# A change to a kernel

A Trainium2 kernel in raw Bass. Each change is traced through the code before it is run; then its result is given, and at the end why.

## The inputs

From the reference program:

~~~python
D_MODEL = 1024
BATCH = 1
SEQ = 2048
DEPTH = 1
D_INNER = 2 * D_MODEL
ATTN_HEADS = 16
ATTN_HEAD_DIM = 64
D_ATTN = ATTN_HEADS * ATTN_HEAD_DIM
DILATED_PATTERNS = ((128, 1), (512, 4), (2048, 16))
ATTN_BLOCK = 128
D_SSM = D_INNER - D_ATTN
SSM_HEAD_DIM = 64
SSM_HEADS = D_SSM // SSM_HEAD_DIM
SSM_GROUPS = 2
D_STATE = 128
CONV_K = 4
CHUNK = 128
D_CONV = D_SSM + 2 * SSM_GROUPS * D_STATE
D_IN_PROJ = 4 * D_ATTN + D_SSM + D_CONV + SSM_HEADS
NORM_EPS = 1e-6
DT_MIN = 1e-3
DT_MAX = 1e-1
kernel_name = 'hymba_dilated_attn_mamba2_hybrid'
_drawn_inputs = setup_inputs
def setup_inputs(seed: int = 0) -> dict:
    key = jax.random.key(seed)
    ks = jax.random.split(key, 12)
    f32 = jnp.float32
    x = jax.random.normal(ks[0], (BATCH, SEQ, D_MODEL), f32)
    norm_pre_w = 1.0 + 0.1 * jax.random.normal(ks[1], (DEPTH, D_MODEL), f32)
    w_in = jax.random.normal(ks[2], (DEPTH, D_MODEL, D_IN_PROJ), f32) * D_MODEL ** -0.5
    conv_w = jax.random.normal(ks[3], (DEPTH, CONV_K, D_CONV), f32) * CONV_K ** -0.5
    conv_b = 0.02 * jax.random.normal(ks[4], (DEPTH, D_CONV), f32)
    dt0 = jnp.exp(jax.random.uniform(ks[5], (DEPTH, SSM_HEADS), f32, math.log(DT_MIN), math.log(DT_MAX)))
    dt_bias = dt0 + jnp.log(-jnp.expm1(-dt0))
    a_log = jnp.log(jax.random.uniform(ks[6], (DEPTH, SSM_HEADS), f32, 1.0, 16.0))
    d_skip = 1.0 + 0.1 * jax.random.normal(ks[7], (DEPTH, SSM_HEADS), f32)
    ssm_norm_w = 1.0 + 0.1 * jax.random.normal(ks[8], (DEPTH, D_SSM), f32)
    w_out = jax.random.normal(ks[9], (DEPTH, D_INNER, D_MODEL), f32) * D_INNER ** -0.5
    norm_post_w = 1.0 + 0.1 * jax.random.normal(ks[10], (DEPTH, D_MODEL), f32)
    return {'x': x, 'norm_pre_w': norm_pre_w, 'w_in': w_in, 'conv_w': conv_w, 'conv_b': conv_b,
            'dt_bias': dt_bias, 'a_log': a_log, 'd_skip': d_skip, 'ssm_norm_w': ssm_norm_w,
            'w_out': w_out, 'norm_post_w': norm_post_w}
def setup_inputs(seed=0):
    import zlib
    import numpy as np
    out = dict(_drawn_inputs(seed))
    spreads = {}
    factors = {'conv_b': 2.979}
    for name, (base, spread) in spreads.items():
        noise = np.random.default_rng([zlib.crc32(name.encode()), seed]).standard_normal(out[name].shape)
        drawn = base * np.exp(spread * noise) if base else spread * noise
        out[name] = __import__('jax').numpy.asarray(drawn.astype(out[name].dtype))
    for name, factor in factors.items():
        out[name] = (out[name] * factor).astype(out[name].dtype)
    return out
~~~

## The kernel

This version passes the check below. Parts that the changes do not touch are left out, as marked.

~~~python
from contextlib import ExitStack
import numpy as np
import concourse.bass as bass
from concourse import mybir
ALU = mybir.AluOpType
ACT = mybir.ActivationFunctionType
F32 = mybir.dt.float32
F32R = mybir.dt.float32r
I32 = mybir.dt.int32
P = 128
SEQ = 2048
D_MODEL = 1024
HEADS = 16
HEAD_DIM = 64
# ... lines 15 to 17 left out
SSM_GROUPS = 2
HEADS_PER_GROUP = SSM_HEADS // SSM_GROUPS
D_STATE = 128
CONV_K = 4
CHUNK = 128
# ... lines 23 to 26 left out
BANK = 512
KT = D_MODEL // P
TB = SEQ // BANK
TT = SEQ // P
BIG = 1e30
LN2 = float(np.log(2.0))
FT = (D_PROJ - SSM_HEADS) // P
V_COL, G_COL, Z_COL = 2 * D_ATTN, 3 * D_ATTN, 4 * D_ATTN
# ... lines 35 to 39 left out
CONVOLVED = "xbc"
# ... lines 41 to 49 left out
def segment_steps(eng, step):
    previous = None
    for kind, a, b in SEGMENTS:
        step(kind, a, previous)
        if b - a > 1:
            with eng.Fori(a + 1, b) as pair:
                step(kind, pair, kind)
# ... lines 57 to 62 stand in the diff
            return ctx.enter_context(nc.sbuf_tensor(name, shape, dt))
        def sem(name):
            return ctx.enter_context(nc.semaphore(name))
# ... lines 66 to 71 left out
        fm = [sb(f"fm{b}", [P, SEQ]) for b in range(2)]
        conv_in = sb("conv_in", [P, CONV_K - 1 + SEQ])
        half_tanh = sb("half_tanh", [P, SEQ])
        tok = sb("tok_tile", [P, TT, P])
# ... lines 76 to 85 left out
        mm = [ctx.enter_context(nc.psum_tensor(f"mm{i}", [P, BANK], F32)) for i in range(TB)]
        turn = [ctx.enter_context(nc.psum_tensor(f"turn{i}", [P, BANK], F32)) for i in range(4)]
# ... lines 88 to 118 left out
        tok_view = dram["tok"].rearrange("(n p) f -> p n f", p=P)
        def is_first(pair):
            return isinstance(pair, int) and pair == 0
        def is_last(pair):
            return isinstance(pair, int) and pair == PAIRS - 1
# ... lines 124 to 129 stand in the diff
            if previous is not None and previous in TURNED:
                eng.wait_ge(turned, (before_pair(TURNED, previous, pair - 1) * 2 + b + 1) * TB)
        def turned_in(kind, pair, previous):
# ... lines 133 to 140 left out
        with nc.Block() as block:
            @block.sync
            def _(sp):
                def load_w(pair, b):
                    if not is_first(pair):
# ... lines 146 to 177 left out
                def store_turned(kind, pair, b):
                    sp.wait_ge(tok_made, (turn_index(kind, pair, b) + 1) * TB)
                    sp.dma_start(tok_view[:, :, bass.ds((pair * 2 + b) * P, P)], tok[:, :, :]).then_inc(tok_out, 16)
                segment_steps(sp, step)
                sp.wait_ge(dt_made, TB)
                sp.dma_start(dram["dt"], fm[0][0:SSM_HEADS, :]).then_inc(dt_out, 16)
# ... lines 184 to 188 left out
            def _(pool):
# ... lines 190 to 192 left out
                pool.affine_select(out=ident[:, :], in_=ident[:, :], compare_op=ALU.not_equal, fill=1.0,
                                   base=0, pattern=[[-1, P]], channel_multiplier=1).then_inc(consts_made, 1)
# ... lines 195 to 203 left out
            def _(act):
                def split_high(pair, b):
                    act.wait_ge(w_landed[b], (pair + 1) * 16)
                    if not is_first(pair):
                        act.wait_ge(product[TB - 1], pair * 2 + b - 1)
                    act.activation(w_hi[b][:, :, :], w_raw[b][:, :, :], ACT.Copy).then_inc(w_hi_made[b], 1)
                def square(i):
# ... lines 211 to 214 left out
                    act.activation(root[:, i:i + 1], sum_sq[:, i:i + 1], ACT.Sqrt, bias=eps[:, 0:1],
                                   scale=1.0 / D_MODEL).then_inc(rooted, 1)
                def read_product(kind, pair, b, tb, previous):
                    act.wait_ge(product[tb], pair * 2 + b + 1)
# ... lines 219 to 226 stand in the diff
                           .then_inc(gate_tanh, 1)
                    else:
                        if tb == 0 and (b == 1 or previous in CONVOLVED):
                            act.wait_ge(conv_step, (before_pair(CONVOLVED, kind, pair) * 2 + b) * CONV_K)
                        if tb == 0 and kind == "x" and b == 0:
                            act.wait_ge(padded, 1)
                        lo = CONV_K - 1 + tb * BANK
                        act.activation(conv_in[:, lo:lo + BANK], mm[tb][:, :], ACT.Copy).then_inc(read_out[tb], 1)
# ... lines 235 to 241 left out
                for i in range(TT):
                    if i + 1 < TT:
                        square(i + 1)
                    for h in range(2):
                        act.wait_ge(u_turned, 2 * i + h + 1)
                        act.activation(u_hi[:, h * 4:h * 4 + 4, i * P:(i + 1) * P],
                                       turn[2 * (i % 2) + h][:, :].rearrange("p (k t) -> p k t", t=P),
                                       ACT.Copy).then_inc(u_hi_made, 1)
# ... lines 250 to 258 left out
                def step(kind, pair, previous):
                    if is_first(pair):
                        return
                    for b in range(2):
# ... lines 263 to 266 left out
                        if kind in CONVOLVED:
                            done = before_pair(CONVOLVED, kind, pair) * 2 + b + 1
                            act.wait_ge(conv_step, done * CONV_K)
                            act.activation(half_tanh[:, :], fm[b][:, :], ACT.Tanh).then_inc(conv_tanh, 1)
                segment_steps(act, step)
                act.wait_ge(fm_out[0], 16 * total_pairs(STORED))
                for tb in range(TB):
                    act.wait_ge(product[tb], FT + 1)
                    act.activation(fm[0][0:SSM_HEADS, block_cols(tb)], mm[tb][0:SSM_HEADS, :],
                                   ACT.Copy).then_inc(dt_made, 1)
            @block.vector
            def _(dve):
                def normalise(i):
# ... lines 280 to 284 left out
                    dve.scalar_tensor_tensor(out=u_tok[i % 2], in0=x_tok[i % 2], scalar=inv_rms[:, i:i + 1],
                                             in1=w_row, op0=ALU.mult, op1=ALU.mult).then_inc(normed, 1)
# ... lines 287 to 296 left out
                dve.wait_ge(normed, TT)
# ... lines 298 to 312 left out
                def convolve(kind, pair, b, previous):
# ... lines 314 to 325 left out
                    dve.scalar_tensor_tensor(out=fm[b][:, :], in0=half_tanh[:, :], scalar=1.0, in1=fm[b][:, :],
                                             op0=ALU.add, op1=ALU.mult).then_inc(fm_made[b], 1)
# ... lines 328 to 346 left out
            def _(pe):
                def multiply(pair, b, tb):
# ... lines 349 to 351 left out
                    if not (is_first(pair) and b == 0):
                        pe.wait_ge(read_out[tb], t)
                    for k in range(KT):
                        pe.matmul(mm[tb][:, :], w_hi[b][:, k, :], u_hi[:, k, block_cols(tb)], start=(k == 0), stop=False)
                        pe.matmul(mm[tb][:, :], w_hi[b][:, k, :], u_lo[:, k, block_cols(tb)], start=False, stop=False)
                        last = pe.matmul(mm[tb][:, :], w_lo[b][:, k, :], u_hi[:, k, block_cols(tb)],
                                         start=False, stop=(k == KT - 1))
                    last.then_inc(product[tb], 1)
                def turn_tile(kind, pair, b):
                    n = turn_index(kind, pair, b)
                    pe.wait_ge(fm_made[b], pair + 1)
                    for q in range(TB):
                        if not (isinstance(n, int) and n == 0):
                            pe.wait_ge(tok_made, (n - 1) * TB + q + 1)
                        for i in range(4):
                            tt = 4 * q + i
                            last = pe.transpose(turn[q][:, i * P:(i + 1) * P], fm[b][:, tt * P:(tt + 1) * P],
                                                ident[:, :])
                        last.then_inc(turned, 1)
                pe.wait_ge(consts_made, 3)
                for i in range(TT):
                    pe.wait_ge(normed, i + 1)
                    for h in range(2):
                        if i >= 2:
                            pe.wait_ge(u_lo_made, 2 * (i - 2) + h + 1)
                        for k in range(4):
                            last = pe.transpose(turn[2 * (i % 2) + h][:, k * P:(k + 1) * P],
                                                u_tok[i % 2][:, (h * 4 + k) * P:(h * 4 + k + 1) * P], ident[:, :])
                        last.then_inc(u_turned, 1)
                    if i in EARLY:
                        b, tb = EARLY[i]
                        pe.wait_ge(u_lo_made, 2 * (tb + 1) * TB)
                        multiply(0, b, tb)
                pe.wait_ge(u_lo_made, 2 * TT)
# ... lines 386 to 388 left out
                rows = (CONV_K + 1) * n_conv
                pe.transpose(turn[0][:, 0:rows], tap_rows[:, :], ident[0:rows, 0:rows]).then_inc(taps_turned, 1)
                def step(kind, pair, previous):
                    for b in range(2):
                        if not is_first(pair):
                            for tb in range(TB):
                                multiply(pair, b, tb)
                        for k, r, bb in turned_in(kind, pair, previous):
                            if bb == 1 - b:
                                if kind == "v" and isinstance(pair, int):
                                    pe.wait_ge(taps_halved, 1)
                                turn_tile(k, r, bb)
# ... lines 401 to 409 stand in the diff
GROUP = 8
WIDE = HEAD_DIM + 2
def attend(nc, dram, dt_bias, a_log, cum_tok, dt_tok):
    with ExitStack() as ctx:
        def sb(name, shape, dt=F32):
            return ctx.enter_context(nc.sbuf_tensor(name, shape, dt))
        def sem(name):
# ... lines 417 to 423 stand in the diff
        k_high = [sb(f"k_high{b}", [P, SEQ], F32R) for b in range(2)]
        k_rest = [sb(f"k_rest{b}", [P, SEQ], F32R) for b in range(2)]
        g = sb("g", [P, SEQ])
        v_nat = [sb(f"v_nat{b}", [P, TT, HEAD_DIM]) for b in range(2)]
        v_cls = [sb(f"v_cls{b}", [P, CLASS_UNITS, HEAD_DIM]) for b in range(2)]
        masked = [sb(f"masked{r}", [P, BANK]) for r in range(RING)]
        probs = [sb(f"probs{r}", [P, BANK]) for r in range(RING)]
        probs_t = [sb(f"probs_t{r}", [P, BANK]) for r in range(RING)]
        dist, rem = masked[0][:, :].bitcast(I32), masked[1][:, :].bitcast(I32)
        count, near = masked[2], masked[3]
        cls_out = [sb(f"cls_out{b}", [P, CLASS_UNITS, WIDE]) for b in range(2)]
        cls_nat = [sb(f"cls_nat{b}", [P, TT, WIDE]) for b in range(2)]
        nat_out = [sb(f"nat_out{b}", [P, TT, HEAD_DIM]) for b in range(2)]
        nat_min = [sb(f"nat_min{b}", [P, TT]) for b in range(2)]
        nat_sum = [sb(f"nat_sum{b}", [P, TT]) for b in range(2)]
        both_min = sb("both_min", [P, TT])
# ... lines 440 to 444 left out
        scale = sb("scale", [P, 2, TT])
        part_a = sb("part_a", [P, TT, HEAD_DIM])
        part_b = sb("part_b", [P, TT, HEAD_DIM])
        merged = sb("merged", [P, TT, 2, HEAD_DIM])
        gated = sb("gated", [P, SEQ])
# ... lines 450 to 454 left out
        dt, cum = (merged[:, 0:TT // 2, :, :].rearrange("p a b c -> p (a b c)")[:, i * SEG_LEN:(i + 1) * SEG_LEN]
# ... lines 456 to 458 left out
        ps_s = [ctx.enter_context(nc.psum_tensor(f"ps_s{i}", [P, BANK], F32)) for i in range(S_BANKS)]
        ps_t = [ctx.enter_context(nc.psum_tensor(f"ps_t{i}", [P, BANK], F32)) for i in range(2)]
        ps_o = [ctx.enter_context(nc.psum_tensor(f"ps_o{i}", [P, BANK], F32)) for i in range(2)]
        ps_x = ctx.enter_context(nc.psum_tensor("ps_x", [P, BANK], F32))
        made = sem("made")
        masks_made = sem("masks_made")
        raw_in = {x: sem(f"{x}_in") for x in "qk"}
        high_made = {x: sem(f"{x}_high_made") for x in "qk"}
        split = {x: sem(f"{x}_split") for x in "qk"}
        v_in = [sem(f"v_in{b}") for b in range(2)]
        g_in = sem("g_in")
        scored = sem("scored")
# ... lines 471 to 478 left out
        x_read = sem("x_read")
# ... lines 480 to 495 left out
        class Unit:
            def __init__(self, p):
                self.b, self.s = divmod(p, UNITS)
                self.group = self.s // GROUP
# ... lines 500 to 507 stand in the diff
                    self.sum = cls_out[self.b][:, self.s, HEAD_DIM:HEAD_DIM + 1]
                else:
# ... lines 510 to 518 stand in the diff
                self.width = self.blocks * P
        STEPS = 2 * UNITS
        unit = [Unit(p) for p in range(STEPS)]
        GATE_STEP = {16: 0, 20: 1, 24: 2, 28: 3}
        MERGE_STEP = 3
        DT_TURN_STEP = 16
        HIGH_STEPS = {5 + 2 * i: (x, i % 4) for i, x in enumerate("qqqqkkkk")}
# ... lines 526 to 532 left out
        def is_first(pair):
            return is_int(pair, 0)
# ... lines 535 to 548 left out
        def copy_probs(eng, pair, p, copy):
            u, base = unit[p], pair * STEPS
            eng.wait_ge(probs_turned, base + p + 1)
            wait(eng, weighed, base + p - RING + 1)
            copy(probs_t[p % RING][:, 0:u.width], ps_t[p % 2][:, 0:u.width]).then_inc(probs_t_made[p % 2], 1)
        def high_of(x, b, n):
            cols = slice(n * BANK, (n + 1) * BANK)
            return (q_parts if x == "q" else k_high)[b][:, cols], raw[x][:, cols]
        def take_rest(eng, x, b):
# ... lines 558 to 560 left out
            else:
                ins = eng.tensor_tensor(k_rest[b][:, :], raw[x][:, :], k_high[b][:, :].bitcast(F32), ALU.subtract)
            ins.then_inc(split[x], 1)
        def merge(eng, head, b):
            eng.wait_ge(scales_made, head + 1)
            wait(eng, merge_part, head * 3)
            for j, (dst, src) in enumerate(((part_a, nat_out[b][:, :, :]), (part_b, cls_nat[b][:, :, 0:HEAD_DIM]))):
                eng.tensor_tensor(dst[:, :, :], src, scale[:, j, :].unsqueeze(2).broadcast_to([P, TT, HEAD_DIM]),
                                  ALU.mult).then_inc(merge_part, 1)
# ... lines 570 to 573 left out
        last_banks = [ps_x] + ps_s
        with nc.Block() as block:
            @block.sync
# ... lines 577 to 583 stand in the diff
                        for rows in (slice(0, HEAD_DIM), slice(HEAD_DIM, P)):
                            sp.dma_start(raw[x][rows, :], feat[bass.ds(head * HEAD_DIM + at, HEAD_DIM), :])\
                              .then_inc(raw_in[x], 16)
                def relayout(head, b):
                    sp.wait_ge(group_out, head * (UNITS // GROUP) + CLASS_UNITS // GROUP)
                    rows = P // CLASSES
                    for c in range(CLASSES):
                        for j in range(CLASSES):
                            sp.dma_start(cls_nat[b][c:P:CLASSES, j:TT:CLASSES, :],
                                         cls_out[b][j * rows:(j + 1) * rows, c:CLASS_UNITS:CLASSES, :])\
                              .then_inc(relaid, 16)
                def load_head(head, b, is_last=False):
                    wait(sp, weighed, (head - 1) * UNITS)
                    cols = bass.ds(head * HEAD_DIM + V_COL, HEAD_DIM)
# ... lines 598 to 604 stand in the diff
                        load_qk(head + 1)
                    if b == 1:
                        wait(sp, x_read, (head - 1) * (TB // 2) + 1)
                        sp.dma_start(g[:, :], feat[bass.ds((head - 1) * HEAD_DIM + G_COL, P), :]).then_inc(g_in, 16)
# ... lines 609 to 622 left out
                for n in range(TB):
                    sp.wait_ge(x_read, (HEADS // 2 - 1) * TB + n + 2)
                    cols = slice(n * BANK, (n + 1) * BANK)
                    sp.dma_start(dram["attn"][D_ATTN - P:D_ATTN, cols], gated[:, cols]).then_inc(last_out, 16)
                sp.wait_ge(last_out, 16 * TB)
# ... lines 628 to 643 stand in the diff
                def store(pair):
                    pool.wait_ge(x_read, (pair + 1) * TB + 1)
                    pool.dma_start(dram["attn"][bass.ds(pair * P, P), :], gated[:, :]).then_inc(stored, 16)
                def head_turn(head, b, has_before=True, has_next=True):
                    if has_before:
                        merge(pool, head - 1, 1 - b)
                    if has_next:
                        wait(pool, scored, head * UNITS)
                        if has_before:
                            pool.wait_ge(merge_part, head * 3)
                        for x in "qk":
                            pool.wait_ge(high_made[x], (head + 2) * TB)
                            take_rest(pool, x, 1 - b)
                            if x == "q":
                                pool.wait_ge(split[x], head + 2)
                head_turn(0, 0, has_before=False)
                pool.wait_ge(cum_made, 1)
                pool.dma_start(dram["cum"].rearrange(by_segment, s=SEGS), cum).then_inc(stored, 16)
                pool.wait_ge(stored, 16)
                pool.wait_ge(x_read, 1)
                head_turn(1, 1)
# ... lines 665 to 673 left out
            def _(dve):
# ... lines 675 to 689 left out
                def take_ratio():
# ... lines 691 to 694 left out
                    dt_op(dve.tensor_tensor(gap, gap, expd, ALU.mult))
                def take_softplus():
                    dve.wait_ge(dt_logged, 1)
                    dt_op(dve.tensor_tensor(gap, gap, log1, ALU.mult))
                    dt_op(dve.tensor_tensor(is_tiny, is_tiny, expd, ALU.mult))
                    dt_op(dve.tensor_tensor(gap, gap, is_tiny, ALU.add))
                    dt_op(dve.scalar_tensor_tensor(out=dt, in0=dt_raw, scalar=0.0, in1=gap, op0=ALU.max, op1=ALU.add))
                def cumulate():
                    dt_op(dve.tensor_scalar(size, dt, dt_cols[:, 2:3], -1.0, ALU.mult, ALU.mult))
                    dt_op(dve.memset(keep, 1.0))
                    dt_op(dve.memset(keep.rearrange("p (a b) -> p a b", b=CHUNK)[:, :, 0:1], 0.0))
                    dve.tensor_tensor_scan(cum, keep, size, 0.0, ALU.mult, ALU.add).then_inc(cum_made, 1)
                def keep_tokens():
                    dve.wait_ge(tok_turned, 1)
                    for j, dst in enumerate((cum_tok, dt_tok)):
                        done = dve.tensor_copy(dst[:, :, :].rearrange("p (s a) h -> p a s h", a=2),
                                        ps_x[:, j * 2 * P:(j + 1) * 2 * P]
                                        .rearrange("p (a s h) -> p a s h", a=2, h=SSM_HEADS))
                    done.then_inc(x_read, 1)
                dve.wait_ge(made, 3)
                mask_op(dve.tensor_scalar(rem, dist, CLASSES - 1, None, ALU.bitwise_and))
                mask_op(dve.tensor_scalar(count[:, :], rem, 0, None, ALU.is_equal))
                mask_op(dve.tensor_scalar(near[:, :], dist, SPAN, None, ALU.is_le))
                mask_op(dve.tensor_tensor(count[:, :], count[:, :], near[:, :], ALU.add))
                mask_op(dve.tensor_scalar(near[:, :], count[:, :], 0.0, BIG, ALU.is_equal, ALU.mult))
                mask_op(dve.tensor_scalar(class_mask[:, :], count[:, :], 2.0, -LN2, ALU.is_equal, ALU.mult))
                mask_op(dve.tensor_tensor(class_mask[:, :], class_mask[:, :], near[:, :], ALU.add))
                dve.wait_ge(made, 7)
                for x in "qk":
                    dve.wait_ge(high_made[x], TB)
                    take_rest(dve, x, 0)
                def mask(pair, p):
                    u, base = unit[p], pair * STEPS
                    dve.wait_ge(scored, base + p + 1)
                    wait(dve, exped, base + p - RING + 1)
                    if u.s == 0:
                        wait(dve, scales_made, pair * 2 + u.b - 1)
                    dve.sem_inc(dve_waited, 1)
                    dve.tensor_tensor_reduce(out=masked[p % RING][:, 0:u.width], in0=ps_s[p % S_BANKS][:, 0:u.width],
                                             in1=u.mask, scale=1.0, scalar=3e38, op0=ALU.add, op1=ALU.min,
                                             accum_out=u.min).then_inc(masked_made, 1)
                def merge_drops(head, b):
                    mins = [nat_min[b][:, :], cls_nat[b][:, :, HEAD_DIM + 1]]
                    at = head * 9
                    dve.wait_ge(relaid, (head + 1) * CLASSES * CLASSES * 16)
# ... lines 740 to 745 left out
                def merge_scales(head, b):
                    sums = [nat_sum[b][:, :], cls_nat[b][:, :, HEAD_DIM]]
                    at = head * 9
                    dve.wait_ge(weights_made, head + 1)
                    for j in range(2):
                        dve.tensor_tensor(part_sum[:, j, :], sums[j], weight[:, j, :], ALU.mult).then_inc(merge_step, 1)
# ... lines 752 to 757 left out
                    dve.tensor_tensor(scale[:, 0, :], weight[:, 0, :], inv_denom[:, :], ALU.mult).then_inc(merge_step, 1)
                    dve.tensor_tensor(scale[:, 1, :], weight[:, 1, :], inv_denom[:, :], ALU.mult).then_inc(merge_step, 1)
                    dve.wait_ge(merge_step, at + 9)
                    dve.sem_inc(scales_made, 1)
                def gate_read(n, pair, bank=ps_x):
                    dve.wait_ge(gate_turned, pair * TB + n + 1)
                    if n == 0:
                        dve.wait_ge(g_in, (pair + 1) * 16)
                        dve.wait_ge(stored, (pair + 1) * 16)
                    cols = slice(n * BANK, (n + 1) * BANK)
                    dve.scalar_tensor_tensor(out=gated[:, cols], in0=bank[:, :], scalar=0.5, in1=g[:, cols],
                                             op0=ALU.mult, op1=ALU.mult).then_inc(x_read, 1)
                def copy_most(pair, p):
                    copy_probs(dve, pair, p, lambda o, i: dve.tensor_copy(o, i))
                def side(pair, p):
                    b, s = divmod(p, UNITS)
                    if is_first(pair) and b == 0:
                        if s == 4:
# ... lines 776 to 806 left out
            def _(act):
                def take_high(x, b, n, head):
                    if n == 0:
                        act.wait_ge(raw_in[x], (head + 1) * 32)
                        wait(act, scored, (head - 1) * UNITS)
                    dst, src = high_of(x, b, n)
                    act.activation(dst, src, ACT.Copy).then_inc(high_made[x], 1)
# ... lines 814 to 816 left out
                act.activation(expd, size, ACT.Exp, scale=-1.0).then_inc(dt_exped, 1)
# ... lines 818 to 822 left out
                def exponentiate(pair, p):
                    u, base = unit[p], pair * STEPS
                    if u.s == 0:
                        wait(act, scales_made, pair * 2 + u.b - 1)
                    act.wait_ge(masked_made, base + p + 1)
                    wait(act, probs_turned, base + p - RING + 1)
                    act.activation(probs[p % RING][:, 0:u.width], masked[p % RING][:, 0:u.width], ACT.Exp,
                                   bias=u.min, scale=-1.0, accum_out=u.sum).then_inc(exped, 1)
# ... lines 831 to 840 left out
                def weights(head):
                    act.wait_ge(merge_step, head * 9 + 3)
                    act.activation(weight[:, :, :], drop[:, :, :], ACT.Exp, scale=-1.0).then_inc(weights_made, 1)
# ... lines 844 to 852 left out
                def body(pair):
                    if is_first(pair):
                        exponentiate(pair, 0)
                    for p in range(STEPS):
                        ahead(exponentiate, pair, p, 1)
                        if p % 4 == 2:
                            copy_probs(act, pair, p, lambda o, i: act.activation(o, i, ACT.Copy))
# ... lines 860 to 864 left out
            def _(pe):
                def score(pair, p):
                    u, base = unit[p], pair * STEPS
                    if u.s == 0:
                        pe.wait_ge(split["q"], pair * 2 + u.b + 1)
# ... lines 870 to 878 stand in the diff
                    wait(pe, probs_t_made[p % 2], pair * (STEPS // 2) + p // 2)
                    for j in range(u.blocks):
                        last = pe.transpose(ps_t[p % 2][:, j * P:(j + 1) * P], probs[p % RING][:, j * P:(j + 1) * P],
                                            ident[:, :])
                    last.then_inc(probs_turned, 1)
# ... lines 884 to 890 stand in the diff
                    for j in range(u.blocks):
                        last = pe.matmul(ps_o[u.group % 2][:, (u.s % GROUP) * HEAD_DIM:(u.s % GROUP + 1) * HEAD_DIM],
                                         probs_t[p % RING][:, j * P:(j + 1) * P], u.v[j],
                                         start=(j == 0), stop=(j == u.blocks - 1))
                    last.then_inc(weighed, 1)
                def turn_merged(n, pair, bank=ps_x):
                    pe.wait_ge(merge_part, (pair + 1) * 2 * 3)
                    if bank is ps_x:
                        pe.wait_ge(x_read, pair * TB + n + 1)
                    for j in range(TT // TB):
                        last = pe.transpose(bank[:, j * P:(j + 1) * P],
                                            merged[:, n * 4 + j, :, :].rearrange("p b f -> p (b f)"), ident[:, :])
                    last.then_inc(gate_turned, 1)
                def turn_dt():
                    pe.wait_ge(cum_made, 1)
                    for j, src in enumerate((cum, dt)):
                        for a in range(2):
                            last = pe.transpose(ps_x[:, (2 * j + a) * P:(2 * j + a + 1) * P],
                                                src[:, a * P:(a + 1) * P], ident[:, :])
                    last.then_inc(tok_turned, 1)
                def side(pair, p):
                    b, s = divmod(p, UNITS)
                    if is_first(pair) and p == DT_TURN_STEP:
                        turn_dt()
                    if b == 0 and s in GATE_STEP and not is_first(pair):
                        turn_merged(GATE_STEP[s], pair - 1)
                def body(pair):
                    if is_first(pair):
                        for p in range(3):
                            score(pair, p)
                    for p in range(STEPS):
                        ahead(score, pair, p, 3)
                        turn_probs(pair, p)
                        behind(weigh, pair, p, 2)
                        side(pair, p)
                pe.wait_ge(made, 7)
                loop_pairs(pe, body)
                for p in range(STEPS - 2, STEPS):
                    weigh(HEADS // 2 - 1, p)
                pe.wait_ge(masked_made, HEADS * UNITS)
                for n in range(TB):
                    turn_merged(n, HEADS // 2 - 1, last_banks[n])
def scan_and_project(nc, dram, cum_tok, dt_tok, x, w_out, d_skip, ssm_norm_w, norm_post_w, out):
    with ExitStack() as ctx:
        def sb(name, shape, dt=F32):
            return ctx.enter_context(nc.sbuf_tensor(name, shape, dt))
        def sem(name):
            return ctx.enter_context(nc.semaphore(name))
        def ps(name):
            return ctx.enter_context(nc.psum_tensor(name, [P, BANK], F32))
        KO = 2 * D_MODEL // P
        KA = D_ATTN // P
        HD = SSM_HEADS * HEAD_DIM
        GW = HEADS_PER_GROUP * HEAD_DIM
# ... lines 945 to 1007 left out
        with nc.Block() as block:
# ... lines 1009 to 1050 left out
            def _(pool):
# ... lines 1052 to 1056 left out
                pool.affine_select(out=ident[:, :], in_=ident[:, :], compare_op=ALU.not_equal, fill=1.0,
                                   base=0, pattern=[[-1, P]], channel_multiplier=1).then_inc(S["made"], 1)
                pool.affine_select(out=causal[:, :], in_=causal[:, :], compare_op=ALU.is_ge, fill=0.0,
                                   base=0, pattern=[[1, P]], channel_multiplier=-1).then_inc(S["made"], 1)
# ... lines 1061 to 1123 left out
            def _(dve):
                def take_low(tiles):
                    for t in tiles:
                        raw = wo_raw[t % ROOMS]
                        dve.wait_ge(S["wo_hi_made"], t + 1)
                        if t < KA:
                            done = dve.tensor_tensor(wo_lo[:, t, :], raw, wo_hi[:, t, :].bitcast(F32), ALU.subtract)
                        else:
                            done = dve.scalar_tensor_tensor(out=wo_lo[:, t, :], in0=raw, scalar=norm_w[:, t - KA:t - KA + 1],
# ... lines 1133 to 1144 left out
                def body(c):
# ... lines 1146 to 1148 left out
                    last = cum_b[:, :, CHUNK - 1:CHUNK].rearrange("p h a -> p (h a)")
# ... lines 1150 to 1176 left out
                    for g in range(SSM_GROUPS):
                        st = state[:, heads_of[g], :].rearrange("p h d -> p (h d)")
                        done = dve.tensor_tensor(st, st, ps_state[g][:, :], ALU.add)
# ... lines 1180 to 1337 left out
        return nc.dram_tensor(name, shape, F32, kind="Internal").ap()
# ... lines 1339 to 1367 left out
~~~

## The check

Each version is built for the chip and then run in the instruction-level simulator with its race detector on. The run must end, and the outputs must be finite and agree with the reference within bounds. A version can fail by a data race, a semaphore race, a deadlock, NaN or inf, wrong values, a read of memory that it has not written, or a refusal by the build. The simulator fills memory that was never written with NaN and refuses most reads of bytes that still belong to an earlier tile. The race detector takes semaphore waits and drains, with what follows from them, as order. Queue order serves between TensorE's matmuls and transposes, except in the row-tile case below; on another engine it does not order a compute instruction's write after an earlier compute instruction's read, whatever the distance. It also counts as data races, when nothing orders them, two engines on one PSUM bank and 32-partition quadrant, reads included; two matmuls from different row tiles of one tiling mode into one bank and quadrant; and two Pool instructions in which different Q7 cores both read or both write the same 16 partitions, the cores being counted from each operand's start partition. A wait on an engine's compute instruction covers its earlier compute instructions. Most reads of SBUF or PSUM bytes last written under another tensor's name are refused, padding included.

## Change 1, to the kernel above

~~~diff
--- before.py
+++ after.py
@@ -57,6 +57,7 @@
         previous = kind
 D_X0 = Z_COL + D_SSM
 D_B0 = D_X0 + D_SSM
+CLASSES = 4
 def project(nc, dram, x, norm_pre_w, w_in, conv_w, conv_b):
     with ExitStack() as ctx:
         def sb(name, shape, dt=F32):
@@ -124,6 +125,9 @@
         EARLY = {3: (0, 0), 5: (1, 0), 7: (0, 1), 9: (1, 1), 11: (0, 2), 13: (1, 2)}
         def block_cols(tb):
             return slice(tb * BANK, (tb + 1) * BANK)
+        def by_class(b, tb):
+            n = BANK // CLASSES
+            return fm[b][:, :].rearrange("p (c i) -> p c i", c=CLASSES)[:, :, tb * n:(tb + 1) * n]
         def free_fm(eng, pair, b, previous):
             if previous is not None and previous in STORED:
                 eng.wait_ge(fm_out[b], (before_pair(STORED, previous, pair - 1) + 1) * 16)
@@ -219,8 +223,12 @@
                     if kind in "qkv":
                         if tb == 0:
                             free_fm(act, pair, b, previous)
-                        done = act.activation(fm[b][:, block_cols(tb)], mm[tb][:, :], ACT.Copy,
-                                              scale=-HEAD_DIM ** -0.5 if kind == "q" else 1.0)
+                        if kind == "k":
+                            done = act.activation(by_class(b, tb), mm[tb][:, :].rearrange("p (i c) -> p c i", c=CLASSES),
+                                                  ACT.Copy)
+                        else:
+                            done = act.activation(fm[b][:, block_cols(tb)], mm[tb][:, :], ACT.Copy,
+                                                  scale=-HEAD_DIM ** -0.5 if kind == "q" else 1.0)
                         done.then_inc(read_out[tb], 1)
                     elif kind in "gz":
                         act.activation(half_tanh[:, block_cols(tb)], mm[tb][:, :], ACT.Tanh, scale=0.5)\
@@ -401,9 +409,9 @@
                 segment_steps(pe, step)
                 for tb in range(TB):
                     multiply(PAIRS, 0, tb)
-CLASSES = 4
 CLASS_LEN = SEQ // CLASSES
 CLASS_BLOCKS = CLASS_LEN // P
+SHARE = P // CLASSES
 SPAN = 128
 UNITS = CLASSES * CLASS_BLOCKS + TT
 CLASS_UNITS = CLASSES * CLASS_BLOCKS
@@ -417,7 +425,7 @@
             return ctx.enter_context(nc.semaphore(name))
         S_BANKS, RING = 3, 4
         ident = sb("ident_b", [P, P])
-        near_mask = sb("near_mask", [P, 2 * P])
+        near_mask = sb("near_mask", [P, 2, CLASSES, SHARE])
         class_mask = sb("class_mask", [P, CLASS_LEN])
         raw = {x: sb(f"raw_{x}", [P, SEQ]) for x in "qk"}
         q_parts = [sb(f"q_parts{b}", [P, SEQ], F32R) for b in range(2)]
@@ -500,8 +508,8 @@
                 if self.s < CLASS_UNITS:
                     n, c = divmod(self.s, CLASSES)
                     self.blocks = n + 1
-                    self.q_cols = slice(n * BANK + c, (n + 1) * BANK, CLASSES)
-                    self.k_cols = slice(c, self.blocks * BANK, CLASSES)
+                    self.q = q_parts[self.b][:, n * BANK + c:(n + 1) * BANK:CLASSES]
+                    self.k = [k[self.b][:, c * CLASS_LEN:c * CLASS_LEN + self.blocks * P] for k in (k_high, k_rest)]
                     self.mask = class_mask[:, CLASS_LEN - self.blocks * P:]
                     self.v = [v_cls[self.b][:, c * CLASS_BLOCKS + j, :] for j in range(self.blocks)]
                     self.min = cls_out[self.b][:, self.s, HEAD_DIM + 1:HEAD_DIM + 2]
@@ -510,9 +518,10 @@
                     n = self.s - CLASS_UNITS
                     first = max(n - 1, 0)
                     self.blocks = n + 1 - first
-                    self.q_cols = slice(n * P, (n + 1) * P)
-                    self.k_cols = slice(first * P, (n + 1) * P)
-                    self.mask = near_mask[:, 2 * P - self.blocks * P:]
+                    self.q = q_parts[self.b][:, n * P:(n + 1) * P]
+                    self.k = [k[self.b][:, :].rearrange("p (c n i) -> p n c i", c=CLASSES, i=SHARE)[:, first:n + 1, :, :]
+                              for k in (k_high, k_rest)]
+                    self.mask = near_mask[:, :, :, :].rearrange("p n c i -> p (n c i)")[:, 2 * P - self.blocks * P:]
                     self.v = [v_nat[self.b][:, j, :] for j in range(first, n + 1)]
                     self.min = nat_min[self.b][:, n:n + 1]
                     self.sum = nat_sum[self.b][:, n:n + 1]
@@ -577,7 +586,7 @@
             def _(sp):
                 feat, tok = dram["feat"], dram["tok"]
                 v_by_class = tok.rearrange("(n i c) f -> c i n f", n=CLASS_BLOCKS, c=CLASSES)
-                v_natural = tok.rearrange("(n i) f -> i n f", i=P)
+                v_natural = tok.rearrange("(n i c) f -> c i n f", i=SHARE, c=CLASSES)
                 def load_qk(head):
                     for x, at in (("q", 0), ("k", D_ATTN)):
                         wait(sp, split[x], head)
@@ -598,7 +607,9 @@
                     for c in range(CLASSES):
                         sp.dma_start(v_cls[b][:, c * CLASS_BLOCKS:(c + 1) * CLASS_BLOCKS, :], v_by_class[c][:, :, cols])\
                           .then_inc(v_in[b], 16)
-                    sp.dma_start(v_nat[b][:, :, :], v_natural[:, :, cols]).then_inc(v_in[b], 16)
+                    for c in range(CLASSES):
+                        sp.dma_start(v_nat[b][c * SHARE:(c + 1) * SHARE, :, :], v_natural[c][:, :, cols])\
+                          .then_inc(v_in[b], 16)
                     if not is_int(head, 0):
                         relayout(head - 1, 1 - b)
                     if not is_last:
@@ -628,16 +639,18 @@
             @block.gpsimd
             def _(pool):
                 pool.memset(ident[:, :], 0.0).then_inc(made, 1)
-                pool.memset(near_mask[:, :], 0.0).then_inc(made, 1)
+                pool.memset(near_mask[:, :, :, :], 0.0).then_inc(made, 1)
                 pool.iota(dist, pattern=[[-1, CLASS_LEN]], base=CLASS_LEN - P, channel_multiplier=1).then_inc(made, 1)
                 pool.wait_ge(made, 3)
                 pool.affine_select(out=ident[:, :], in_=ident[:, :], compare_op=ALU.not_equal, fill=1.0,
                                    base=0, pattern=[[-1, P]], channel_multiplier=1).then_inc(made, 1)
-                pool.affine_select(out=near_mask[:, :], in_=near_mask[:, :], compare_op=ALU.is_ge, fill=BIG,
-                                   base=0, pattern=[[1, 2 * P]], channel_multiplier=-1).then_inc(made, 1)
+                pool.affine_select(out=near_mask[:, :, :, :], in_=near_mask[:, :, :, :], compare_op=ALU.is_ge, fill=BIG,
+                                   base=SPAN - P, pattern=[[P, 2], [1, CLASSES], [CLASSES, SHARE]],
+                                   channel_multiplier=-1).then_inc(made, 1)
                 pool.wait_ge(made, 5)
-                pool.affine_select(out=near_mask[:, :], in_=near_mask[:, :], compare_op=ALU.is_ge, fill=BIG,
-                                   base=SPAN, pattern=[[-1, 2 * P]], channel_multiplier=1).then_inc(made, 1)
+                pool.affine_select(out=near_mask[:, :, :, :], in_=near_mask[:, :, :, :], compare_op=ALU.is_ge, fill=BIG,
+                                   base=P, pattern=[[-P, 2], [-1, CLASSES], [-CLASSES, SHARE]],
+                                   channel_multiplier=1).then_inc(made, 1)
                 pool.wait_ge(masks_made, 7)
                 pool.affine_select(out=class_mask[:, :], in_=class_mask[:, :], compare_op=ALU.is_ge, fill=BIG,
                                    base=CLASS_LEN - P, pattern=[[-1, CLASS_LEN]], channel_multiplier=1).then_inc(made, 1)
@@ -870,9 +883,8 @@
                         pe.wait_ge(split["k"], pair * 2 + u.b + 1)
                     wait(pe, masked_made, base + bank_user(p) + 1)
                     bank = ps_s[p % S_BANKS][:, 0:u.width]
-                    pe.matmul(bank, q_parts[u.b][:, u.q_cols], k_high[u.b][:, u.k_cols], start=True, stop=False)
-                    pe.matmul(bank, q_parts[u.b][:, u.q_cols], k_rest[u.b][:, u.k_cols], start=False, stop=True)\
-                      .then_inc(scored, 1)
+                    pe.matmul(bank, u.q, u.k[0], start=True, stop=False)
+                    pe.matmul(bank, u.q, u.k[1], start=False, stop=True).then_inc(scored, 1)
                 def turn_probs(pair, p):
                     u, base = unit[p], pair * STEPS
                     pe.wait_ge(exped, base + p + 1)
@@ -884,7 +896,7 @@
                 def weigh(pair, p):
                     u = unit[p]
                     if u.s == 0:
-                        pe.wait_ge(v_in[u.b], (pair + 1) * (CLASSES + 1) * 16)
+                        pe.wait_ge(v_in[u.b], (pair + 1) * 2 * CLASSES * 16)
                     pe.wait_ge(probs_t_made[p % 2], pair * (STEPS // 2) + p // 2 + 1)
                     if u.s % GROUP == 0:
                         wait(pe, group_out, pair * (STEPS // GROUP) + p // GROUP - 1)
~~~

### Trace

1. The diff, hunk by hunk:
 - `CLASSES = 4` moves above `project`.
 - `by_class(b, tb)` is a new view of `fm[b]`.
 - For kind "k", the ACT read-out writes `by_class` from `mm[tb]` viewed as `p c i`. Other kinds keep the old write.
 - `SHARE = P // CLASSES` = 32 is added.
 - `near_mask` becomes `[P, 2, 4, 32]`, still 256 fp32 per partition.
 - Class units get `self.q` and `self.k`. Keys are contiguous at `c * CLASS_LEN`.
 - Natural units get a key view in the order n, c, i, and a flattened mask slice.
 - `v_natural` becomes `c i n f`.
 - `v_nat[b]` loads through four DMAs, each incrementing `v_in[b]`.
 - The Pool memset and both `affine_select`s on `near_mask` take the new shape, patterns and bases.
 - `score` uses `u.q` and `u.k`.
 - `weigh` waits for `(pair + 1) * 2 * CLASSES * 16`.

2. K write layout. n = 512 // 4 = 128. The source view `p (i c) -> p c i` of a bank has element (c, i) at column 4i+c, that is token 512tb + 4i + c. The destination is fm column 512c + 128tb + i.
 - tb=0, c=0 fills columns 0..127 with tokens 0,4,...,508.
 - tb=1, c=2 fills 1152..1279 with tokens 514,518,....
 - tb=3, c=3 fills 1920..2047, ending in token 2047.
 Overall, token 4m+c sits at 512c+m. The four trips cover all 2048 columns once. Both APs are `[P, 4, 128]`, with a PSUM fp32 read and an SBUF fp32 write, both legal on ScalarE. The dropped scale argument was 1.0 for k.

3. Does the scattered write at tb=0 hit columns still being stored? Previously tb=0 touched only columns 0..511. `if tb == 0: free_fm(act, pair, b, previous)` precedes the write, and `eng.wait_ge(fm_out[b], (before_pair(STORED, previous, pair - 1) + 1) * 16)` waits on a completed DMA. That count is 16 per stored pair, so one DMA covers the whole tile and the wait frees every column. The turned branch likewise waits through all TB groups. Closed for the printed part.

4. Can the store leave before the scattered columns are complete? The store's wait lines are left out. One 16-increment per pair and b means the store ships the whole row range and needs all four blocks, which is what the new layout needs too. `read_out[tb]` increments are kept. PE's `pe.wait_ge(read_out[tb], t)` before reusing `mm[tb]` is unaffected.

5. Who else reads k features? `load_qk` copies full rows into `raw["k"]`. `take_high` works on 512-column slices from the same columns in source and destination, and `take_rest` is elementwise over the full tile, so the permutation carries into `k_high` and `k_rest`. Turned kinds are transposed in natural order. The `kind == "v"` and `kind == "q"` tests imply separate kinds, though SEGMENTS is left out. Q remains natural.

6. Class units.
 - s=0: n=0, c=0, blocks 1. Q columns are 0:512:4, keys 0:128 = tokens 0,4,...,508, as before.
 - s=6: n=1, c=2, blocks 2. Keys are 1024:1280 = tokens 2,6,...,1022. The old slice was 2:1024:4, the same 256 tokens in the same order.
 - s=15: n=3, c=3. Keys are 1536:2048, 512 wide, within the tile and one bank.
 `v_cls` and `class_mask` keep the order.

7. Natural units. The view `p (c n i) -> p n c i` has n=16 and i=32, with address 512c + 32n + i. That column holds token 4(32n+i)+c = 128n + 4i + c.
 - s=16: n=0, first=0, blocks=1, 128 keys.
 - s=17: blocks 0 and 1, 256 keys.
 - s=31: n=15, blocks 14 and 15. The last address is 1536+480+31 = 2047.
 Each set is the old one with each block permuted to position 32c+i.

8. Is that moving operand legal? It is an SBUF partition dimension plus three free dims: steps 32, 512, 1, counts blocks, 4, 32. Dim 0 steps one row, and the later dims stay inside the 2048-element row, so the Trainium skill's SBUF rule that partitions come only from dim 0 is met. Moving size is at most 256 and the output is 256 contiguous fp32 in one bank. The dtype stays F32R on both sides. The element counts match `bank`, 128 or 256. The skill's tensor layout holds four dims. Whether the builder insists on equal rank between output and moving operand is not shown, and nothing printed indicates such a demand.

9. Mask values. Query p, key offset col = 128j + c + 4i from the block before, so distance = 128 + p - col. The first select has base SPAN-P = 0, value 128j + c + 4i - p, kept at ≥0: distance ≤128. The second has base 128, value 128 - 128j - c - 4i + p ≥0: distance ≥0. Samples:
 - p=0, j=0, c=0, i=0: distance 128, both kept.
 - p=5, j=1, c=2, i=1: col 134, second value -1, filled with BIG, correct since the key is in the future.
 - p=127, j=1, c=3, i=31: col 255, distance 0, kept.
 Flattened position 128j + 32c + i matches the score column. With blocks=1 the slice is 128:256, j=1, correct.

10. Mask ordering. The memset is instruction 1 or 2 of `made`. `pool.wait_ge(made, 3)` comes before the first select, and `pool.wait_ge(made, 5)` before the second. The count is unchanged, so DVE's `made` wait of 7 holds. All four selects' shapes agree with their pattern counts 2, 4, 32. `near_mask` is fully written under its own name before use, and its byte size is unchanged.

11. Values. Transposed probabilities put key 32c+i of a block on partition 32c+i. `v_natural[c]` is [i, n, f] with token 128n + 4i + c, loaded into `v_nat[b][c*32:(c+1)*32]`. For c=3, partitions 96..127 are written. Partition 37 (c=1, i=5) holds token 128n+21, and the key there is 4·5+1 = 21. Source and destination are both [32,16,64]. The four DMAs write disjoint partitions and together all 128, so no stale or NaN rows remain. Each has 512 runs of 256 bytes, far from the descriptor limit.

12. Count on `v_in`. Four class DMAs plus four natural ones give 8·16 = 128 per head. The wait is 128 at pair 0 and 1024 at pair 7. Could a later head's increments meet an earlier wait? `load_head` first waits `weighed` for (head-1)*UNITS, meaning head-2, the last user of the same b, is finished. Its own `v_in` wait has passed by then, and its reads of `v_nat[b]` too. The increments are therefore ordered.

13. Remaining sync. `score` still issues two matmuls per unit with start on the first and one `scored` increment. Softmax minimum and sum do not depend on key order within a row. Outputs stay in query order, so `relayout` and the merge are untouched. Rounding changes only by summation order within a block.

14. Weighing: layout, mask, value order and counts agree. The riskiest new access is the natural key view `[:, first:n + 1, :, :]`, whose order is matched by `v_nat[b][c * SHARE:(c + 1) * SHARE, :, :]` and the pattern `[[P, 2], [1, CLASSES], [CLASSES, SHARE]]`. The residual risk is a builder objection to that three-free-dim operand, or something in the omitted store lines. The forecast is that the version passes.

Verdict before the run: it passes the check (chance of passing: 86 in 100).

### Result

The version passed the check. It also gave the right result on a Trainium2 chip.

## Why change 1 passed

A near version was refused by the build:

~~~text
AssertionError: matmul: the stationary operand (lhsT) lowers to [[2048, 128], [512, 4], [1, 32]], which must be a [K, M] pattern with exactly one free dimension (got 3 dims including the partition dim); slice or rearrange lhsT so its free dims merge (the compiler back end: "RHS AP can only have one free dimension")
  line 544, in loop_pairs: body(0)
  line 957, in body: ahead(score, pair, p, 3)
  line 558, in ahead: do(pair, p + n)
  line 909, in score: pe.matmul(bank, q, u.tokens_of(k_high, u.k_cols), start=True, stop=False)
~~~

From that version to this one (the hunks that bear on the fault; 10 others are left out):

~~~diff
--- before.py
+++ after.py
@@ -224,9 +224,10 @@
                         if tb == 0:
                             free_fm(act, pair, b, previous)
-                        if kind == "v":
-                            done = act.activation(fm[b][:, block_cols(tb)], mm[tb][:, :], ACT.Copy, scale=0.5)
+                        if kind == "k":
+                            done = act.activation(by_class(b, tb), mm[tb][:, :].rearrange("p (i c) -> p c i", c=CLASSES),
+                                                  ACT.Copy)
                         else:
-                            done = act.activation(by_class(b, tb), mm[tb][:, :].rearrange("p (i c) -> p c i", c=CLASSES),
-                                                  ACT.Copy, scale=-HEAD_DIM ** -0.5 if kind == "q" else 1.0)
+                            done = act.activation(fm[b][:, block_cols(tb)], mm[tb][:, :], ACT.Copy,
+                                                  scale=-HEAD_DIM ** -0.5 if kind == "q" else 1.0)
                         done.then_inc(read_out[tb], 1)
                     elif kind in "gz":
@@ -510,6 +509,6 @@
                     n, c = divmod(self.s, CLASSES)
                     self.blocks = n + 1
-                    self.q_cols = slice(c * CLASS_LEN + n * P, c * CLASS_LEN + (n + 1) * P)
-                    self.k_cols = slice(c * CLASS_LEN, c * CLASS_LEN + self.blocks * P)
+                    self.q = q_parts[self.b][:, n * BANK + c:(n + 1) * BANK:CLASSES]
+                    self.k = [k[self.b][:, c * CLASS_LEN:c * CLASS_LEN + self.blocks * P] for k in (k_high, k_rest)]
                     self.mask = class_mask[:, CLASS_LEN - self.blocks * P:]
                     self.v = [v_cls[self.b][:, c * CLASS_BLOCKS + j, :] for j in range(self.blocks)]
@@ -520,19 +519,12 @@
                     first = max(n - 1, 0)
                     self.blocks = n + 1 - first
-                    self.q_cols = slice(n * SHARE, (n + 1) * SHARE)
-                    self.k_cols = slice(first * SHARE, (n + 1) * SHARE)
-                    self.mask = (near_mask if n else first_mask)[:, :, :].rearrange("p c i -> p (c i)")
+                    self.q = q_parts[self.b][:, n * P:(n + 1) * P]
+                    self.k = [k[self.b][:, :].rearrange("p (c n i) -> p n c i", c=CLASSES, i=SHARE)[:, first:n + 1, :, :]
+                              for k in (k_high, k_rest)]
+                    self.mask = near_mask[:, :, :, :].rearrange("p n c i -> p (n c i)")[:, 2 * P - self.blocks * P:]
                     self.v = [v_nat[self.b][:, j, :] for j in range(first, n + 1)]
                     self.min = nat_min[self.b][:, n:n + 1]
                     self.sum = nat_sum[self.b][:, n:n + 1]
                 self.width = self.blocks * P
-            def tokens_of(self, tile, cols):
-                if self.s < CLASS_UNITS:
-                    return tile[self.b][:, cols]
-                return tile[self.b][:, :].rearrange("p (c i) -> p c i", c=CLASSES)[:, :, cols]
-            def block_of(self, tile, j):
-                if self.s < CLASS_UNITS:
-                    return tile[:, j * P:(j + 1) * P]
-                return tile[:, 0:self.width].rearrange("p (c i) -> p c i", c=CLASSES)[:, :, j * SHARE:(j + 1) * SHARE]
         STEPS = 2 * UNITS
         unit = [Unit(p) for p in range(STEPS)]
@@ -906,7 +884,6 @@
                     wait(pe, masked_made, base + bank_user(p) + 1)
                     bank = ps_s[p % S_BANKS][:, 0:u.width]
-                    q = u.tokens_of(q_parts, u.q_cols)
-                    pe.matmul(bank, q, u.tokens_of(k_high, u.k_cols), start=True, stop=False)
-                    pe.matmul(bank, q, u.tokens_of(k_rest, u.k_cols), start=False, stop=True).then_inc(scored, 1)
+                    pe.matmul(bank, u.q, u.k[0], start=True, stop=False)
+                    pe.matmul(bank, u.q, u.k[1], start=False, stop=True).then_inc(scored, 1)
                 def turn_probs(pair, p):
                     u, base = unit[p], pair * STEPS
@@ -914,5 +891,5 @@
                     wait(pe, probs_t_made[p % 2], pair * (STEPS // 2) + p // 2)
                     for j in range(u.blocks):
-                        last = pe.transpose(ps_t[p % 2][:, j * P:(j + 1) * P], u.block_of(probs[p % RING], j),
+                        last = pe.transpose(ps_t[p % 2][:, j * P:(j + 1) * P], probs[p % RING][:, j * P:(j + 1) * P],
                                             ident[:, :])
                     last.then_inc(probs_turned, 1)
~~~

The likeliest break was a permuted view as a matmul's stationary operand. A natural unit's keys, where it has two blocks, take three free dims here, `rearrange("p (c n i) -> p n c i", c=CLASSES, i=SHARE)[:, first:n + 1, :, :]`. The key is the moving operand, and the build and chip accepted it. The query stays the stationary one with a single free dim: `q_parts[self.b][:, n * P:(n + 1) * P]`, or a step-4 slice for class units. This holds because only kind "k" is written through `by_class`, so q remains in token order.

The near version permuted q too and passed `q = u.tokens_of(q_parts, u.q_cols)`. Its lowering `[[2048, 128], [512, 4], [1, 32]]` is 4 runs of 32, a stride of 512 apart: a natural unit's query block. The message comes from `ahead(score, pair, p, 3)`, so likely p + 3 = 16, the first natural unit. The one-free-dimension rule for lhsT comes from the message. For a natural unit of two blocks, the near version's `u.block_of(probs[p % RING], j)` gives the transpose's data two free dims as well (4 runs of 32, a stride of 64 apart); with one block they merge. By `out = in.T @ identity` that is likely a second refusal, not run. The new version takes contiguous `probs` columns.

Order also agrees: position 32c+i holds token 128n+4i+c in keys, mask and `v_nat`.

The trace in hindsight. The forecast was right. Steps 7, 9 and 11 decide the values: keys, mask and V share one order. Step 8 checked only the moving operand's dims; it did not check the stationary one, where the near version failed, though step 5's "Q remains natural" and step 6's query slice give the fact that closes it. Step 10 is false in "All four selects' shapes agree with their pattern counts 2, 4, 32": only the two selects on `near_mask` have those counts; those on `ident` and `class_mask` have one pattern dim, 128 and 512. Step 4 rested on left-out store lines, step 5 partly on the left-out SEGMENTS. The result settles step 8's doubt about three free dims on the moving operand, and the omitted store lines for this run.

To carry over. When a layout change permutes matmul operands, check the stationary operand separately: outside the DoubleRow modes its free dims must merge into one, while in this kernel the moving operand was accepted with three; then match the key order against mask and V.
